# A change to a kernel

A Trainium2 kernel in raw Bass. Each change is traced through the code before it is run; then its result is given, and at the end why.

## The inputs

From the reference program:

~~~python
D_MODEL = 2048
BATCH = 1
SEQ = 256
DEPTH = 1
N_MIXERS = 3
D_FF = 4 * D_MODEL
D_PLE = 256
NORM_EPS = 1e-6
LN_EPS = 1e-5
NEG = -1e30
NSA_HEADS = 16
NSA_KV_HEADS = 4
NSA_HPG = NSA_HEADS // NSA_KV_HEADS
NSA_HEAD_DIM = D_MODEL // NSA_HEADS
NSA_CMP_LEN = 32
NSA_CMP_STRIDE = 16
NSA_CMP_HIDDEN = NSA_HEAD_DIM
NSA_SEL_LEN = 64
NSA_SEL_TOPK = 16
NSA_SEL_LOCAL = 2
NSA_WINDOW = 512
NSA_Q_BLOCK = 32
NSA_FORCE = 1e9
NSA_IN_WIDTH = NSA_HEADS * NSA_HEAD_DIM + 6 * NSA_KV_HEADS * NSA_HEAD_DIM + 3 * NSA_HEADS
CONV_WIDTH = 31
CONV_INNER = D_MODEL
GLA_HEADS = 4
GLA_DK = D_MODEL // 2 // GLA_HEADS
GLA_DV = D_MODEL // GLA_HEADS
GLA_GATE_RANK = 16
GLA_GATE_NORM = 16.0
GLA_CHUNK = 64
GLA_IN_WIDTH = 2 * GLA_HEADS * GLA_DK + 2 * GLA_HEADS * GLA_DV + GLA_GATE_RANK
N_MIXERS_2 = 4
HEAD_DIM = 64
N_HEADS = D_MODEL // HEAD_DIM
N_KV_HEADS = N_HEADS // 4
GQA_GROUP = N_HEADS // N_KV_HEADS
WINDOW = 128
Q_BLOCK = 128
DIFF_HEADS = D_MODEL // (2 * HEAD_DIM)
def setup_inputs(seed=0):
    out = dict(first_inputs(seed))
    for name, value in second_inputs(seed + 1).items():
        if name != "x":
            out[name + "_2"] = value
    return out
def setup_inputs(seed=0):
    import zlib
    import numpy as np
    out = dict(_drawn_inputs(seed))
    spreads = {}
    factors = {'norm_mix': 6.166,
     'norm_ffn': 9.225,
     'norm_ple': 200.0,
     'nsa_cmp_pos_k': 22.749,
     'nsa_cmp_pos_v': 35.265,
     'swa_sinks_2': 3.333,
     'p': 8.0,
     'ple_w_proj': 8.0,
     'ple_w_gate': 8.0}
    for name, (base, spread) in spreads.items():
        noise = np.random.default_rng([zlib.crc32(name.encode()), seed]).standard_normal(out[name].shape)
        drawn = base * np.exp(spread * noise) if base else spread * noise
        out[name] = __import__('jax').numpy.asarray(drawn.astype(out[name].dtype))
    for name, factor in factors.items():
        out[name] = (out[name] * factor).astype(out[name].dtype)
    return out
~~~

## The kernel

This version passes the check below. Parts that the changes do not touch are left out, as marked.

~~~python
from contextlib import ExitStack
import numpy as np
P = 128
S = 256
D = 2048
DT = D // P
QT = S // P
EPS = 1e-6
NEG = -1e30
HEADS, KVG, HPG = 16, 4, 4
CL, CS = 32, 16
NCMP = (S - CL) // CS + 1
NPAD = 32
# ... lines 14 to 16 left out
CH = 16
# ... lines 18 to 29 left out
WIDE = 4 * P
# ... lines 31 to 46 left out
PB, UB, ZB = {}, {}, {}
# ... lines 48 to 51 left out
    PB[_name], UB[_name], ZB[_name] = _p, _u, _z
# ... lines 53 to 70 left out
PO, NPAR = columns([("g_mix", DT), ("g_ffn", DT), ("g_ple", DT), ("g_fin", DT), ("g0", DT), ("g1", DT), ("g2", DT),
# ... lines 72 to 122 left out
def program(nc, xT, pT, wstream, consts, setup, params, grows, xrows, out):
# ... lines 124 to 130 left out
    with ExitStack() as ctx:
# ... lines 132 to 139 left out
        A = sb("A", [P, DT, 2, S], FR)
        H = sb("H", [P, CH, 2, S], FR)
# ... lines 142 to 185 left out
        xN = x[:, :, :].rearrange("p a b -> p (a b)").rearrange("p (t d) -> p t d", t=QT)
# ... lines 187 to 209 left out
        def gain(name, t):
            return par[:, ds(PO[name][0] + t, 1)]
# ... lines 212 to 219 left out
        z_ready = sem("z_ready")
        z_used = sem("z_used")
# ... lines 222 to 247 left out
        in_xr, wo_sq, wo_turned, wo_hi, a1_ready = (sem(n) for n in ("in_xr", "wo_sq", "wo_turned", "wo_hi", "a1_ready"))
# ... lines 249 to 251 left out
        fd_sq, fd_turned, fd_hi, a2_ready = (sem(n) for n in ("fd_sq", "fd_turned", "fd_hi", "a2_ready"))
# ... lines 253 to 276 left out
        def nsa_product(t, e0, e):
            i, cols = (e - e0) // 2, with_cmp(t, e0, e) + (t + 1) * P
# ... lines 279 to 302 left out
        def _(sp):
            g1 = PO["g_mix"][1]
            sp.dma_start(raw[:, 0, 0:WIDE], wstream[0, :, 0:WIDE]).then_inc(half_landed, 16)
            sp.dma_start(raw[:, 0, WIDE:], wstream[0, :, WIDE:]).then_inc(raw_landed[0], 16)
# ... lines 307 to 322 left out
            for t in range(QT):
                for f in range(4):
                    sp.wait_ge(fin_out, 4 * t + f + 1)
                    w = slice(f * WIDE, f * WIDE + WIDE)
                    sp.dma_start(out[:, t, w], xN[:, t, w]).then_inc(out_done, 16)
            sp.wait_ge(out_done, 16 * 4 * QT)
        @block.tensor
        def _(pe):
            pe.sem_inc(piece_used, SLOTS)
            def units(p, p0, u, u0, n, K, moving, ready=None, between={}, narrow=False, banks=4, mixed=0, free=None, begin=0, halved=(), **first):
                blocks = order(n, K, mixed, **first)
                for q in range(begin, len(blocks) // BLK):
# ... lines 335 to 341 left out
                    def arrive(j, k):
# ... lines 343 to 346 left out
                        if ready and j == 0:
                            pe.wait_ge(*ready(k))
                    def cols(i):
# ... lines 350 to 391 left out
            def rows_group(p, p0, u, u0, K, src, ready=None, between={}, upper=False):
                for t in range(QT):
                    if not upper:
                        pe.wait_ge(z_ready, u + t + 1)
                for k in range(K):
                    if ready:
                        pe.wait_ge(*ready(k))
                    if k % 2 == 0:
                        pe.wait_ge(lo_ready, p + (k // 2 + 1))
                    s, w = (p0 + k // 2) % SLOTS, slice(k % 2 * WIDE, k % 2 * WIDE + WIDE)
                    for t in range(QT):
                        tok = slice(t * P, t * P + P)
                        bank = psum[(u0 + t) % 4 + (4 if upper else 0)]
                        nc.tensor.matmul(bank[:, :], src[:, k, 0, tok], whi[:, s, w], start=(k == 0), stop=False)
                        nc.tensor.matmul(bank[:, :], src[:, k, 0, tok], wlo[:, s, w], start=False, stop=False)
                        last = nc.tensor.matmul(bank[:, :], src[:, k, 1, tok], whi[:, s, w], start=False, stop=(k == K - 1))
                    if k % 2 == 1:
                        last.then_inc(piece_used, 1)
                        if k // 2 in between:
                            between[k // 2]()
            def turn_rows(f, lo_done, turned):
                if f:
                    pe.wait_ge(lo_done, 4 * f)
                for d in range(4):
# ... lines 416 to 418 left out
                    last.then_inc(turned, 1)
# ... lines 420 to 434 left out
            def natural(p, u, src, between={}, pitch=1, ready=None, banks=None):
                for k in range(DT):
# ... lines 437 to 441 left out
                    if ready:
                        pe.wait_ge(*ready(k))
# ... lines 444 to 457 left out
            def nsa_scores(n):
# ... lines 459 to 462 left out
                pe.wait_ge(z_used, 4 + ZB["q"] + 4 * g + (2 if n % 3 == 0 else 4))
# ... lines 464 to 473 left out
            def nsa_turn(n):
                _, t, _, _, probs = nsa_block(n)
                pe.wait_ge(nsa["scaled"], n + 1)
                for b in range(2):
# ... lines 478 to 482 left out
                    last.then_inc(nsa["turned"], 1)
# ... lines 484 to 511 left out
            def cmp_turn(g):
                pe.wait_ge(cp_ready, g + 1)
                for t in range(QT):
# ... lines 515 to 517 left out
                    last.then_inc(nsa["turned"], 1)
# ... lines 519 to 567 left out
            natural(PB["cv"] + 1, UB["cv"] + 2, A, {2 * i: lambda i=i: compress(i) for i in range(2 * CL // BLK)}, pitch=2)
# ... lines 569 to 577 left out
            for k in range(DT):
                w = slice(k * 3 * HEADS, (k + 1) * 3 * HEADS)
                if k:
                    nc.tensor.matmul(bank[:, 0:S], wlo[:, s, w], A[:, k, 0, :], start=False, stop=False)
                last = nc.tensor.matmul(bank, whi[:, s, w], A[:, k, :, :], start=(k == 0), stop=(k == DT - 1))
                if not k:
                    nc.tensor.matmul(bank[:, 0:S], wlo[:, s, w], A[:, k, 0, :], start=False, stop=False)
            last.then_inc(gate_sum, 1)
            wk, wv = slice(DT * 3 * HEADS, DT * 3 * HEADS + P), slice(DT * 3 * HEADS + P, DT * 3 * HEADS + 2 * P)
# ... lines 587 to 600 left out
            def turn_gates():
                pe.wait_ge(z_used, 4 + ZB["misc"] + 1)
# ... lines 603 to 607 left out
            units(PB["q"], PB["q"], UB["q"], UB["q"], 16, DT, lambda j, k: A[:, k, :, :], banks=2,
                  between={q: lambda q=q: nsa_after(q) if q else turn_gates() for q in range(32)})
            def turn_wo(f):
                pe.wait_ge(z_ready, 4 + UB["wo"] + 2 * f + 2)
                turn_rows(f, a1_ready, wo_turned)
            def wo_piece(i, f, h):
                p = PB["wo"] + i
                pe.wait_ge(lo_ready, p + 1)
                for k in range(2 * h, 2 * h + 2):
                    w = slice(k % 2 * WIDE, k % 2 * WIDE + WIDE)
                    for t in range(QT):
                        tok = slice(t * P, t * P + P)
                        bank = psum[(UB["wo"] + 2 * f + t) % 4]
                        nc.tensor.matmul(bank[:, :], H[:, k, 0, tok], whi[:, p % SLOTS, w], start=(k == 0), stop=False)
                        nc.tensor.matmul(bank[:, :], H[:, k, 0, tok], wlo[:, p % SLOTS, w], start=False, stop=False)
                        last = nc.tensor.matmul(bank[:, :], H[:, k, 1, tok], whi[:, p % SLOTS, w], start=False, stop=(k == DT - 1))
                last.then_inc(piece_used, 1)
            pe.wait_ge(z_ready, 4 + UB["wo"])
            for i, (f, h) in enumerate(WO_FIRST):
                if (f, h) == (1, 0):
                    pe.wait_ge(nsa["shift"], NBLOCK)
                pe.wait_ge(nsa["o_ready"], h // 2 * 2 + 2)
# ... lines 630 to 637 stand in the diff
                      lambda j, k: A[:, k, :, :], lambda k: (a1_ready, k + 1), **more)
            def chunk(c, first=0):
                _, fd, o = chunk_at(c)
                with pe.Fori(first, 4) as it:
                    hidden(c, it)
                def down(it, f, **more):
                    rows_group(o * 64 + it * 16 + (PB[fd] + 8 * f), PB[fd] + 8 * f, o * 24 + it * 4 + (UB[fd] + 2 * f), UB[fd] + 2 * f, CH, H,
# ... lines 645 to 651 stand in the diff
                            down(it, f)
            def turn_fd(f):
                pe.wait_ge(z_ready, 4 + UB["fd3"] + 2 * f + 2)
                turn_rows(f, a2_ready, fd_turned)
            hidden(0, 0, mixed=1, between={0: lambda: turn_wo(3), NORM_AT["ff0"]: lambda: spread_rs(1)})
            chunk(0, 1)
            with pe.Fori(1, FF_CHUNKS - 1) as c:
                chunk(c)
            pe.wait_ge(p_ready, 2)
            for f in range(4):
                rows_group(PB["proj"] + f, PB["proj"] + f, UB["proj"] + 2 * f, UB["proj"] + 2 * f, 2, pA, upper=(f >= 2))
# ... lines 663 to 666 left out
            for f in range(4):
                rows_group(PB["gate"] + 8 * f, PB["gate"] + 8 * f, UB["gate"] + 2 * f, UB["gate"] + 2 * f, DT, A,
                           lambda k: (a2_ready, k + 1), {3: lambda: turn_gate(f - 1)} if f else {0: lambda: turn_fd(3)})
            natural(PB["v2"], UB["v2"], H, {5: lambda: turn_gate(3)}, ready=lambda k: (a3_ready, k + 1))
            units(PB["k2"], PB["k2"], UB["k2"], UB["k2"], 4, DT, lambda j, k: H[:, k, :, :],
                  between={NORM_AT["k2"]: lambda: spread_rs(2)})
            def swa_scores(n):
# ... lines 674 to 677 left out
                pe.wait_ge(z_used, 4 + ZB["q2"] + 4 * g + (2 if n % 3 == 0 else 4))
# ... lines 679 to 685 left out
            def swa_turn(n):
                _, t, _, _, probs = swa_block(n)
                pe.wait_ge(swa["scaled"], n + 1)
                for b in range(2):
# ... lines 690 to 694 left out
                    last.then_inc(swa["turned"], 1)
# ... lines 696 to 871 left out
        def _(dve):
            V = nc.vector
            dve.sem_inc(z_ready, UB["kv"] + 4)
            def split_lo(i, s):
                dve.wait_ge(hi_ready, i + 1)
                V.tensor_tensor(wlo[:, s, :], raw[:, s, :], whi[:, s, :].bitcast(F32), ALU.subtract).then_inc(lo_ready, 1)
            def body(p, p0, u, u0, zu, z0, n, K, late=None, lag=1, skip=0, short=0, between={}, dst=None, direct=None, add=False,
# ... lines 879 to 881 left out
                for q in range(LEAD, count + max(AHEAD, LEAD + lag)):
# ... lines 883 to 893 left out
                    for j in at.get(q - LEAD, []):
# ... lines 895 to 899 left out
                        if not dst:
                            dve.wait_ge(z_used, zu + (j + 1))
                        if add:
                            steps(V.tensor_tensor(dst(j), dst(j), bank[:, 0:S], ALU.add))
                            V.tensor_tensor(dst(j), dst(j), bank[:, S:2 * S], ALU.add).then_inc(z_ready, 1)
                            continue
                        V.tensor_reduce(dst(j) if dst else z[:, (z0 + j) % 4, :],
                                        bank[:, :].rearrange("p (h c) -> p c h", h=2), AX, ALU.add).then_inc(z_ready, 1)
            steps = Steps(dve, sum_step)
            def rsqrt(dst, var, n):
                dve.wait_ge(root_ready, n)
                steps(V.reciprocal(dst, dst))
                steps(V.scalar_tensor_tensor(var, var, -0.5, dst, ALU.mult, ALU.mult))
                steps(V.tensor_tensor(var, var, dst, ALU.mult))
                return V.scalar_tensor_tensor(dst, var, 1.5, dst, ALU.add, ALU.mult)
# ... lines 915 to 932 left out
            def norm(dst, n):
# ... lines 934 to 936 left out
                return rsqrt(dst, acc[:, :], n)
# ... lines 938 to 941 left out
            def column_norm(var, ssq_of, dst, n):
# ... lines 943 to 945 left out
                return rsqrt(dst, var, n)
# ... lines 947 to 961 left out
                    f, done = divmod(q - LEAD + 1, per)
                    if f and f <= groups and done == 0:
                        dve.wait_ge(piece_used, p + (SLOTS + q - LEAD + 1))
                        evac(f - 1)
            def tiles_lo(dst, name, f, hi_sem, ready):
                for d in range(4 * f, 4 * f + 4):
# ... lines 968 to 973 stand in the diff
            def values_lo(b, t, bank):
                dve.wait_ge(v_high, b * QT + t + 1)
                return V.scalar_tensor_tensor(vlo[:, b, t, :, :], bank.rearrange("p (g d) -> p g d", g=KVG), rcol[:, t:t + 1],
                                              vT[:, b * QT + t, :].bitcast(F32).rearrange("p (g d) -> p g d", g=KVG),
                                              ALU.mult, ALU.subtract)
            def take_values(pieces, u, v0, col):
# ... lines 980 to 994 left out
            def nsa_maxima(n):
                g, t, e0, e1, _ = nsa_block(n)
                c = slice(8 * t + e0, 8 * t + e1)
                if n >= 3:
                    dve.wait_ge(nsa["turned"], 2 * turn_of(n - 3) + 2)
# ... lines 1000 to 1018 left out
            def nsa_pt_lo(n):
                for b in range(2):
                    dve.wait_ge(nsa["pt_hi"], 2 * n + b + 1)
                    V.tensor_tensor(turned_to(b, 1), psum[6 + b][:, :], turned_to(b, 0).bitcast(F32),
                                    ALU.subtract).then_inc(nsa["pt_high" if b else "pt_low"], 1)
            def nsa_lo(n):
                g, t, _, _, _ = nsa_block(n)
                dve.wait_ge(nsa["o_hi"], 2 * g + 2 - t)
                V.tensor_tensor(swa_out(H, n, 1), psum[4 + t][:, :].rearrange("p (r q) -> p r q", r=HPG),
                                swa_out(H, n, 0).bitcast(F32), ALU.subtract).then_inc(nsa["o_ready"], 1)
            def cmp_shift(g):
# ... lines 1030 to 1036 left out
                V.tensor_tensor(cprob[:, :, :, :], cprob[:, :, :, :], cs[:, 0, :, :].unsqueeze(3).to_broadcast([P, QT, HPG, CS]),
                                ALU.subtract).then_inc(c_shift, 1)
            def cmp_probs(g):
# ... lines 1040 to 1047 left out
                if g:
                    dve.wait_ge(nsa["turned"], 2 * (4 * g - 4 + CMP_TURN) + 2)
# ... lines 1050 to 1053 left out
            def cmp_lo(g):
                for i, t in enumerate((1, 0)):
                    dve.wait_ge(pc_hi, 2 * g + i + 1)
                    dst = pcT[NPAD:2 * NPAD, t, :, :]
                    V.tensor_tensor(dst, psum[6 + t][NPAD:2 * NPAD, :].rearrange("p (r q) -> p r q", r=HPG), dst.bitcast(F32),
                                    ALU.subtract).then_inc(nsa["pt_high" if t else "pt_low"], 1)
            dve.wait_ge(in_g, 16)
            def half_split_lo(h, ready):
                w = slice(h * WIDE, h * WIDE + WIDE)
                V.tensor_tensor(wlo[:, 0, w], raw[:, 0, w], whi[:, 0, w].bitcast(F32), ALU.subtract).then_inc(ready, 1)
            for i in range(BLK + AHEAD):
                for t in (2 * i, 2 * i + 1) if i < BLK else ():
                    dve.wait_ge(x0_hi, t + 1)
                    V.scalar_tensor_tensor(A[:, t, 1, :], x[:, t, :], gain("g_mix", t), A[:, t, 0, :].bitcast(F32), ALU.mult,
                                           ALU.subtract).then_inc(a0_ready, 1)
# ... lines 1069 to 1087 left out
            def blocks_c(b, pos):
                dve.wait_ge(z_used, 4 + ZB["kv"] + 4 * b + 4)
# ... lines 1090 to 1095 left out
            def blocks_lo(b):
                dve.wait_ge(blk_hi, b + 1)
                dve.wait_ge(blk_step, 8 * b + 8)
                V.tensor_tensor(blks[:, b, :, 1, :], blkf[:, :, :, :].rearrange("p l g n -> p l (g n)"),
                                blks[:, b, :, 0, :].bitcast(F32), ALU.subtract).then_inc(blk_ready, 1)
# ... lines 1101 to 1126 left out
            def hidden_lo():
                for b in range(2):
                    dve.wait_ge(ch_hi, b + 1)
                    V.tensor_tensor(pA[:, b, 1, 0:P].rearrange("p (g n) -> p g n", g=KVG)[:, :, 0:NCMP],
                                    ch[:, b * 64:b * 64 + NB].rearrange("p (g n) -> p g n", g=KVG),
                                    pA[:, b, 0, 0:P].rearrange("p (g n) -> p g n", g=KVG)[:, :, 0:NCMP].bitcast(F32),
                                    ALU.subtract).then_inc(h1_ready, 1)
# ... lines 1134 to 1139 left out
            dve.wait_ge(z_used, ZB["misc"] + 1)
            V.tensor_reduce(z[0:3 * HEADS, ZB["misc"] % 4, :], psum[u % 4][0:3 * HEADS, :].rearrange("p (h c) -> p c h", h=2),
# ... lines 1142 to 1151 left out
            V.tensor_tensor(vcmp[2 * NPAD:NROW, :, :], vc, vcmp[0:NPAD, :, :].bitcast(F32), ALU.subtract).then_inc(vcmp_ready, 1)
# ... lines 1153 to 1156 left out
            def wo_in(f):
                dve.wait_ge(in_xr, 16)
                for t in range(QT):
                    w = slice(f * WIDE, f * WIDE + WIDE)
                    V.tensor_tensor(xN[:, t, w], xN[:, t, w], psum[(UB["wo"] + 2 * f + t) % 4][:, :], ALU.add).then_inc(z_ready, 1)
            p = PB["q"]
            for i in range(ATT_PIECES + 2):
# ... lines 1164 to 1182 left out
                if i < 32 and i % 2:
                    j = i // 2
                    dve.wait_ge(piece_used, p + SLOTS + i + 1)
                    dve.wait_ge(z_used, ZB["q"] + j + 1)
                    V.tensor_reduce(z[:, (ZB["q"] + j) % 4, :], psum[(UB["q"] + j % 2) % 4][:, :].rearrange("p (h c) -> p c h", h=2),
                                    AX, ALU.add).then_inc(z_ready, 1)
                for f in range(2):
# ... lines 1190 to 1199 stand in the diff
                diagonal(nrs)
            def hidden(c, it, **more):
                ff, _, o = chunk_at(c)
                body(o * 64 + it * 8 + PB[ff], PB[ff], o * 24 + it * 4 + UB[ff], UB[ff], c * 16 + it * 4 + ZB["ff0"], ZB["ff0"],
                     4, DT, **more)
            def chunk(c, first=0):
                _, fd, o = chunk_at(c)
                with dve.Fori(first, 4) as it:
                    hidden(c, it)
                def fd_in(it, f):
                    for t in range(QT):
# ... lines 1211 to 1223 stand in the diff
                V.tensor_tensor(pA[:, k, 1, :], tC[:, k, :], pA[:, k, 0, :].bitcast(F32), ALU.subtract).then_inc(p_ready, 1)
            chunk(0, 1)
            with dve.Fori(1, FF_CHUNKS - 1) as c:
                chunk(c)
            def proj_in(f):
                if f:
                    dve.wait_ge(z_ready, 4 + UB["proj"] + 2 * f)
                V.tensor_copy(yN[:, 0, f * WIDE:f * WIDE + WIDE], psum[(UB["proj"] + 2 * f) % 4 + f // 2 * 4][:, :]).then_inc(z_ready, 1)
# ... lines 1232 to 1237 left out
            def gate_in(f):
                w = slice(f * WIDE, f * WIDE + WIDE)
                for t in range(QT):
                    dve.wait_ge(z_ready, 4 + UB["gate"] + 2 * f + t + 1)
                    steps(V.tensor_tensor(sig[:, t, :], sig[:, t, :], yN[:, t, w], ALU.mult))
                    V.tensor_tensor(yN[:, t, w], xN[:, t, w], sig[:, t, :], ALU.add).then_inc(ple_x, 1)
                    dve.wait_ge(ple_x, 2 * f + t + 1)
                    V.tensor_tensor(xN[:, t, w], yN[:, t, w], gfrow[:, w], ALU.mult).then_inc(ple_gain, 1)
            def gate_lo(f):
                tiles_lo(H, "g0", f, ple_hi, a3_ready)
            dve.wait_ge(in_gf, 16)
            rows_body(PB["gate"], PB["gate"], 8, 4, gate_in,
                      {2: lambda: fd_lo(3), 3: norm_gate, **{8 * f + 5: lambda f=f: gate_lo(f - 1) for f in range(1, 4)}})
# ... lines 1251 to 1265 left out
            body(PB["k2"], PB["k2"], UB["k2"], UB["k2"], ZB["k2"], ZB["k2"], 4, DT, between={NORM_AT["k2"]: rows_k2})
            st = Steps(dve, swa["step"])
            def swa_maxima(n):
# ... lines 1269 to 1273 left out
                if n >= 3:
                    dve.wait_ge(swa["turned"], 2 * n - 4)
# ... lines 1276 to 1283 left out
                V.tensor_tensor(esk[:, c], sink, mx[:, c], ALU.subtract).then_inc(swa["sinkdiff"], 1)
# ... lines 1285 to 1291 left out
            def swa_copy(n):
                dve.wait_ge(swa["turned"], 2 * n + 2)
                V.tensor_copy(swa_turned_to(n, 1), psum[7][:, :].rearrange("p (e q) -> p e q", e=4)).then_inc(swa["pt_dve"], 1)
            def swa_lo(n):
                g, t, _, _, _ = swa_block(n)
                dve.wait_ge(swa["o_hi"], 2 * g + 2 - t)
                V.tensor_tensor(swa_out(A, n, 1), psum[4 + t][:, :].rearrange("p (r q) -> p r q", r=HPG),
                                swa_out(A, n, 0).bitcast(F32), ALU.subtract).then_inc(swa["o_ready"], 1)
# ... lines 1300 to 1305 left out
            for i in range(ATT_PIECES + 2):
# ... lines 1307 to 1316 left out
                if i < 32 and i % 2:
                    j = i // 2
                    dve.wait_ge(piece_used, p + SLOTS + i + 1)
                    dve.wait_ge(z_used, ZB["q2"] + j + 1)
# ... lines 1321 to 1340 left out
            def post_add(t, f):
# ... lines 1342 to 1344 left out
                V.scalar_tensor_tensor(xN[:, t, w], yN[:, t, w], frs[:, t:t + 1], xN[:, t, w], ALU.mult, ALU.add).then_inc(post_x, 1)
            def post_lo(d):
                dve.wait_ge(post_hi, d + 1)
                V.scalar_tensor_tensor(A[:, d, 1, :], psum[4 + d % 4][:, 0:S], gain("g2", d),
                                       A[:, d, 0, :].bitcast(F32), ALU.mult, ALU.subtract).then_inc(a4_ready, 1)
# ... lines 1350 to 1352 left out
            def post_lo_half(d, t):
                tok = slice(t * P, t * P + P)
                dve.wait_ge(post_hi if t else post_half_hi, d + 1)
                V.scalar_tensor_tensor(A[:, d, 1, tok], psum[4 + d][:, tok], gain("g2", d),
                                       A[:, d, 0, tok].bitcast(F32), ALU.mult, ALU.subtract).then_inc(a4_ready if t else post_half_lo, 1)
# ... lines 1358 to 1391 left out
            for c, n in enumerate(CHUNKS2):
# ... lines 1393 to 1399 left out
                def down2_in(it, f):
                    for t in range(QT):
                        dst = yN[:, t, ds((it * 2 + f) * WIDE, WIDE)]
                        bank = psum[(UB[dn] + 2 * f + t) % 4][:, :]
                        if c == 0:
                            V.tensor_copy(dst, bank).then_inc(z_ready, 1)
                        else:
                            V.tensor_tensor(dst, dst, bank, ALU.add).then_inc(z_ready, 1)
# ... lines 1408 to 1426 left out
            for t in range(QT):
                c = slice(t, t + 1)
                w = slice(3 * WIDE, 4 * WIDE)
# ... lines 1430 to 1441 left out
                for f in range(4):
                    w = slice(f * WIDE, f * WIDE + WIDE)
                    V.scalar_tensor_tensor(xN[:, t, w], lastg[:, t, :] if f == 3 else yN[:, t, w], frs[:, c], xN[:, t, w],
                                           ALU.mult, ALU.add).then_inc(fin_out, 1)
        @block.scalar
        def _(act):
            C = nc.scalar
            def warm(function):
                C.activation(scratch[:, :], ones[:, 0:1], function)
            def split_hi(i, s, lap):
                act.wait_ge(raw_landed[s], lap)
                act.wait_ge(piece_used, i + 1)
                C.copy(whi[:, s, :], raw[:, s, :]).then_inc(hi_ready, 1)
# ... lines 1455 to 1475 left out
                for q in range(LEAD, pieces + AHEAD):
                    if AHEAD <= q < pieces + AHEAD - short:
                        split(p, p0, q, pieces, it)
                    if q - LEAD in between:
                        between[q - LEAD]()
            def tiles_hi(dst, name, f, turned, hi_sem):
# ... lines 1482 to 1487 stand in the diff
                    if i >= 2:
                        act.wait_ge(sq_sem, i - 1)
                    C.activation(gjunk[:, t, :], src[:, t, f * WIDE:f * WIDE + WIDE], ACT.Square,
                                 accum_out=out_ssq[:, t, f:f + 1]).then_inc(sq_sem, 1)
            def load_bias(m):
                windows = bass.AP(tensor=bias_rows, offset=4 * m * RB + 1, ap=[[1, P], [RB, 4], [1, 2 * P]])
                act.dma_start(bias[:, m % 4, :, :] if m % 4 < 3 else pAf, windows).then_inc(bias_in[m % 4], 16)
            def nsa_exp(n):
                _, t, e0, e1, _ = nsa_block(n)
                act.wait_ge(nsa["shift"], n + 1)
                for e in range(e0, e1):
                    i = 8 * t + e
                    last = C.activation(nsa_probs(n, e), nsa_probs(n, e), ACT.Exp, bias=nmx[:, i:i + 1],
                                        accum_out=sums[:, i:i + 1])
                last.then_inc(nsa["exp"], 1)
            def nsa_pt_hi(n):
                for b in range(2):
                    act.wait_ge(nsa["turned"], 2 * turn_of(n) + b + 1)
                    C.copy(turned_to(b, 0), psum[6 + b][:, :]).then_inc(nsa["pt_hi"], 1)
            def nsa_hi(n):
                g, t, _, _, _ = nsa_block(n)
                act.wait_ge(nsa["o_done"], 2 * g + 2 - t)
                C.copy(swa_out(H, n, 0), psum[4 + t][:, :].rearrange("p (r q) -> p r q", r=HPG)).then_inc(nsa["o_hi"], 1)
            def cmp_exp(g):
                act.wait_ge(c_shift, g + 1)
                C.activation(cprob[:, :, :, :], cprob[:, :, :, :], ACT.Exp).then_inc(c_exp, 1)
            def cmp_hi(g):
                act.wait_ge(nsa["turned"], 2 * (4 * g + CMP_TURN) + 2)
                for t in (1, 0):
                    C.copy(pcT[:, t, :, :], psum[6 + t][0:NROW, :].rearrange("p (r q) -> p r q", r=HPG)).then_inc(pc_hi, 1)
            def root(n, dst, var=acc[:, :]):
                act.wait_ge(var_ready, n)
                C.activation(dst, var, ACT.Sqrt).then_inc(root_ready, 1)
            def root_of_last(t, n, sq_sem):
                act.wait_ge(var_ready, n)
                act.wait_ge(sq_sem, 7 + t)
                C.activation(frs[:, t:t + 1], ssq[:, t, 3:4], ACT.Sqrt, bias=pvar[:, t:t + 1], scale=1.0 / D).then_inc(root_ready, 1)
# ... lines 1525 to 1531 left out
            for i in range(BLK + AHEAD):
                if i < BLK:
                    act.wait_ge(in_x[i], 16)
                    for t in (2 * i, 2 * i + 1):
                        C.activation(A[:, t, 0, :], x[:, t, :], ACT.Copy, scale=gain("g_mix", t)).then_inc(x0_hi, 1)
                        if t == 0:
                            act.wait_ge(half_landed, 16)
                            C.copy(whi[:, 0, 0:WIDE], raw[:, 0, 0:WIDE]).then_inc(half_hi, 1)
                if i == 0:
                    act.wait_ge(raw_landed[0], 16)
                    C.copy(whi[:, 0, WIDE:], raw[:, 0, WIDE:]).then_inc(hi_ready, 1)
                else:
                    split(0, 0, i, 0, 0)
                for b in (2 * (i - BLK), 2 * (i - BLK) + 1) if BLK <= i < BLK + 4 else ():
                    C.activation(y[:, 2 * b:2 * b + 2, :], x[:, 2 * b:2 * b + 2, :], ACT.Square).then_inc(x0_sq, 1)
            act.wait_ge(in_c, 16)
            def project(st, it, **more):
                body(it * 8 + PB[st], PB[st], it, 4, DT, **more)
# ... lines 1550 to 1552 left out
            act.wait_ge(a0_ready, DT)
            act.wait_ge(x0_sq, BLK)
            act.dma_start(x[:, :, :].rearrange("p a b -> p (a b)"), xrows).then_inc(in_xr, 16)
            def blocks_hi(b):
                act.wait_ge(blk_step, 8 * b + 8)
                C.copy(blks[:, b, :, 0, :], blkf[:, :, :, :].rearrange("p l g n -> p l (g n)")).then_inc(blk_hi, 1)
# ... lines 1559 to 1565 left out
            for b in range(2):
                last = C.activation(csig[:, b * 64:b * 64 + NB], psum[6][:, b * 64:b * 64 + NB], ACT.Sigmoid)
# ... lines 1568 to 1570 left out
            for b in range(2):
                C.copy(pA[:, b, 0, 0:P].rearrange("p (g n) -> p g n", g=KVG)[:, :, 0:NCMP],
# ... lines 1573 to 1575 left out
            for i in range(ATT_PIECES + 2):
# ... lines 1577 to 1580 left out
                if i == 2:
                    act.wait_ge(gates_turned, 1)
                    C.activation(gts[:, :, :], psum[7][:, 0:QT * 3 * HEADS].rearrange("p (t c) -> p t c", t=QT),
# ... lines 1584 to 1604 left out
                    cmp_exp(g)
                for n in nsa_due("exp", i):
                    nsa_exp(n)
                if i == 44:
                    act.dma_start(tC[:, 0:2, :], pT).then_inc(in_p, 16)
                    act.dma_start(gfrow, grows[0].partition_broadcast(P)).then_inc(in_gf, 16)
            def wo_squares(f):
# ... lines 1612 to 1618 stand in the diff
            def hidden(c, it, **more):
                ff, _, o = chunk_at(c)
                def relu_squared(j):
                    i = c * 16 + it * 4 + j
                    act.wait_ge(z_used, c * 16 + it * 4 + (4 + ZB["ff0"] + j + 1))
                    C.activation(tA[:, j, :], zr[:, j, :], ACT.Relu).then_inc(ff_relu, 1)
                    act.wait_ge(ff_relu, i + 1)
                    C.activation(part(H, it * 4 + j, 0), tA[:, j, :], ACT.Square).then_inc(ff_hi, 1)
                body(o * 64 + it * 8 + PB[ff], PB[ff], o * 8 + it, 4, DT, relu_squared, **more)
# ... lines 1628 to 1631 left out
                if isinstance(c, int) and c:
                    rows_body(PB[fd], PB[fd], 0, 32, {**{8 * f: lambda f=f: fd_squares(f - 1) for f in range(1, 4)},
                                                      **{8 * f + 3: lambda f=f: fd_hi_of(f - 1) for f in range(1, 4)}})
                else:
                    with act.Fori(0, 2) as it:
                        rows_body(o * 64 + it * 16 + PB[fd], PB[fd], o * 4 + it, 16)
            def fd_squares(f):
# ... lines 1639 to 1645 stand in the diff
                C.copy(pA[:, k, 0, :], tC[:, k, :]).then_inc(p_hi, 1)
            chunk(0, 1)
            with act.Fori(1, FF_CHUNKS - 1) as c:
                chunk(c)
            def proj_in(f):
                act.wait_ge(z_ready, 4 + UB["proj"] + 2 * f + 1)
                C.copy(yN[:, 1, f * WIDE:f * WIDE + WIDE], psum[(UB["proj"] + 2 * f + 1) % 4 + f // 2 * 4][:, :]).then_inc(z_ready, 1)
            rows_body(PB["proj"], PB["proj"], 0, 4, {f: lambda f=f: proj_in(f) for f in range(4)})
            chunk(FF_CHUNKS - 1)
            def gate_sigmoid(f):
# ... lines 1656 to 1659 left out
                for t in range(QT):
                    C.activation(sig[:, t, :], psum[(UB["gate"] + 2 * f + t) % 4][:, :], ACT.Sigmoid,
                                 scale=nrs[:, t:t + 1]).then_inc(z_ready, 1)
            def gate_squares(f):
# ... lines 1664 to 1666 left out
                squares(xN, f, ssqB, ple_sq, 2, 4)
            def gate_hi(f):
                tiles_hi(H, "g0", f, ple_turned, ple_hi)
# ... lines 1670 to 1685 left out
            body(PB["k2"], PB["k2"], 0, 4, DT)
# ... lines 1687 to 1690 left out
            def swa_exp(n):
# ... lines 1692 to 1697 left out
                for e in range(e0, e1):
                    i = 8 * t + e
                    last = C.activation(probs[:, e - e0, :], probs[:, e - e0, :], ACT.Exp, bias=nmx[:, i:i + 1],
# ... lines 1701 to 1703 left out
                C.activation(esk[:, c], esk[:, c], ACT.Exp).then_inc(swa["sinkexp"], 1)
            def swa_copy(n):
                act.wait_ge(swa["turned"], 2 * n + 1)
                C.copy(swa_turned_to(n, 0), psum[6][:, :].rearrange("p (e q) -> p e q", e=4)).then_inc(swa["pt_act"], 1)
            def swa_hi(n):
                g, t, _, _, _ = swa_block(n)
                act.wait_ge(swa["o_done"], 2 * g + 2 - t)
                C.copy(swa_out(A, n, 0), psum[4 + t][:, :].rearrange("p (r q) -> p r q", r=HPG)).then_inc(swa["o_hi"], 1)
            def square(t, f):
# ... lines 1713 to 1718 left out
                C.activation(junk[:, t, :], psum[(UB["wo2"] + 2 * f + t) % 4][:, :], ACT.Square, accum_out=ssq[:, t, f:f + 1]).then_inc(wo2_sq, 1)
            def square_x(t, f):
# ... lines 1721 to 1724 left out
                C.activation(junk[:, i % 2, :], xN[:, t, f * WIDE:f * WIDE + WIDE], ACT.Square, accum_out=xssq[:, t, f:f + 1]).then_inc(post_sq, 1)
            def post_hi_of(d):
                act.wait_ge(post_turned, d + 1)
                C.activation(A[:, d, 0, :], psum[4 + d % 4][:, 0:S], ACT.Copy, scale=gain("g2", d)).then_inc(post_hi, 1)
            warm(ACT.Exp)
            for i in range(ATT_PIECES + 2):
# ... lines 1731 to 1738 left out
                if i == 38:
                    act.wait_ge(swa["turned"], 2 * NBLOCK)
# ... lines 1741 to 1746 left out
            for i in range(13):
# ... lines 1748 to 1752 left out
                if 3 <= i < 11:
                    t, w = i % QT, slice((i - 3) // QT * WIDE, (i - 3) // QT * WIDE + WIDE)
                    C.activation(xN[:, t, w], xN[:, t, w], ACT.Copy, scale=rs3c[:, t:t + 1]).then_inc(x_scaled, 1)
# ... lines 1756 to 1761 left out
            def post_hi_half(d, t):
                tok = slice(t * P, t * P + P)
                act.wait_ge(post_turned if t else half_turned, d + 1)
                C.activation(A[:, d, 0, tok], psum[4 + d][:, tok], ACT.Copy, scale=gain("g2", d)).then_inc(post_hi if t else post_half_hi, 1)
# ... lines 1766 to 1784 left out
            for c, n in enumerate(CHUNKS2):
                up, dn = f"up{c}", f"dn{c}"
                def tap(j):
                    act.wait_ge(z_used, 4 + ZB[up] + j + 1)
                    C.activation(c0[:, j % 2, :], ub[:, j % 4, 0:S], ACT.Copy,
                                 scale=par[:, ds(PO["conv"][0] + 3 * (2 * t0 + j), 1)]).then_inc(up_c0, 1)
                def tail(j):
                    if j % 2 == 0:
                        act.wait_ge(up_conv, 2 * t0 + j + 1)
                        C.activation(tC[:, j % 4, :], tB[:, j % 4, :], ACT.Sigmoid).then_inc(up_sig, 1)
                    else:
                        act.wait_ge(up_h, t0 + j // 2 + 1)
                        C.copy(part(H, j // 2, 0), zr[:, j % 4, :]).then_inc(up_hi, 1)
# ... lines 1798 to 1823 left out
        def _(pool):
            G = nc.gpsimd
            pool.sem_inc(z_used, 4)
            G.memset(ones[:, :], 1.0).then_inc(ones_set, 1)
            def take(u, z0, j, fn):
                pool.wait_ge(z_ready, u + (4 + j + 1))
                fn(z[:, (z0 + j) % 4, :]).then_inc(z_used, 1)
# ... lines 1831 to 1840 left out
            for b in range(2):
                with pool.Fori(0, 2) as it:
                    for j in range(4):
                        dst = kvc if b == 0 else keys
# ... lines 1845 to 1866 left out
            def chunk(c):
                ff, fd, o = chunk_at(c)
                with pool.Fori(0, 4) as it:
                    for j in range(4):
# ... lines 1871 to 1876 left out
                        G.tensor_tensor(part(H, it * 4 + j, 1), tB[:, j, :], part(H, it * 4 + j, 0).bitcast(F32),
                                        ALU.subtract).then_inc(ff_ready, 1)
# ... lines 1879 to 1899 left out
            for c, n in enumerate(CHUNKS2):
# ... lines 1901 to 1912 left out
                def product_lo(i):
                    pool.wait_ge(up_h, t0 + i + 1)
                    pool.wait_ge(up_hi, t0 + i + 1)
                    G.tensor_tensor(part(H, i, 1), zr[:, 2 * i % 4 + 1, :], part(H, i, 0).bitcast(F32), ALU.subtract).then_inc(up_ready, 1)
# ... lines 1917 to 1943 left out
def kernel(**inp):
# ... lines 1945 to 1953 left out
    def rows(w):
# ... lines 1955 to 1977 left out
    up, down = a["ffn_w_up_2"][0], a["ffn_w_down_2"][0]
# ... lines 1979 to 2021 left out
~~~

## The check

Each version is built for the chip and then run in the instruction-level simulator with its race detector on. The run must end, and the outputs must be finite and agree with the reference within bounds. A version can fail by a data race, a semaphore race, a deadlock, NaN or inf, wrong values, a read of memory that it has not written, or a refusal by the build. The simulator fills memory that was never written with NaN and refuses most reads of bytes that still belong to an earlier tile.

## Change 1, to the kernel above

~~~diff
--- before.py
+++ after.py
@@ -630,8 +630,7 @@
                 wo_piece(i, f, h)
                 nsa_after(32 + i)
             for f in range(2, 4):
-                rows_group(PB["wo"] + 8 * f, PB["wo"] + 8 * f, UB["wo"] + 2 * f, UB["wo"] + 2 * f, DT, H,
-                           between={2: lambda: turn_wo(2)} if f == 3 else {1: lambda: turn_wo(0), 4: lambda: turn_wo(1)})
+                rows_group(PB["wo"] + 8 * f, PB["wo"] + 8 * f, UB["wo"] + 2 * f, UB["wo"] + 2 * f, DT, H)
             def hidden(c, it, **more):
                 ff, _, o = chunk_at(c)
                 units(o * 64 + it * 8 + PB[ff], PB[ff], o * 24 + it * 4 + UB[ff], UB[ff], 4, DT,
@@ -645,7 +644,7 @@
                                lambda k: (ff_ready, c * CH + (k + 1)), **more)
                 if isinstance(c, int) and c:
                     for f in range(4):
-                        down(f // 2, f % 2, between={2: lambda: turn_fd(f - 1)} if f else {})
+                        down(f // 2, f % 2)
                 else:
                     with pe.Fori(0, 2) as it:
                         for f in range(2):
@@ -968,6 +967,18 @@
                     dve.wait_ge(hi_sem, d + 1)
                     V.scalar_tensor_tensor(dst[:, d, 1, :], psum[4 + d % 4][:, 0:S], gain(name, d), dst[:, d, 0, :].bitcast(F32),
                                            ALU.mult, ALU.subtract).then_inc(ready, 1)
+            def turn_quarters(f, i0, turned):
+                for i in (i0, i0 + 1):
+                    rows = xN[32 * i:32 * i + 32, :, f * WIDE:f * WIDE + WIDE].rearrange("p t (d c) -> p d t c", c=P)
+                    for j in range(4):
+                        cols = z[32 * j:32 * j + 32, :, :].rearrange("p d (t c) -> p d t c", t=QT)
+                        last = V.transpose(cols[:, :, :, 32 * i:32 * i + 32], rows[:, :, :, 32 * j:32 * j + 32])
+                    last.then_inc(turned, 1)
+            def turned_lo(dst, name, f, hi_sem, ready):
+                for d in range(4 * f, 4 * f + 4):
+                    dve.wait_ge(hi_sem, d + 1)
+                    V.scalar_tensor_tensor(dst[:, d, 1, :], z[:, d % 4, :], gain(name, d), dst[:, d, 0, :].bitcast(F32),
+                                           ALU.mult, ALU.subtract).then_inc(ready, 1)
             def first_values():
                 for t in range(QT):
                     V.tensor_scalar(vT[:, t, :], psum[FIRST_BANKS[t]][:, :], rcol[:, t:t + 1], None, ALU.mult).then_inc(v_high, 1)
@@ -1190,10 +1201,23 @@
                     if i == 32 + WO_FIRST.index((f, 7)) + 1:
                         dve.wait_ge(piece_used, p + SLOTS + i)
                         wo_in(f)
+            def wo_turn(f, i0):
+                if i0 == 0:
+                    dve.wait_ge(z_ready, 4 + UB["wo"] + 2 * f + 2)
+                if f == 0:
+                    dve.wait_ge(z_used, 4 + ZB["wo"])
+                elif i0 == 0:
+                    dve.wait_ge(a1_ready, 4 * f)
+                turn_quarters(f, i0, wo_turned)
             def wo_lo(f):
-                tiles_lo(A, "g_ffn", f, wo_hi, a1_ready)
+                if f < 3:
+                    turned_lo(A, "g_ffn", f, wo_hi, a1_ready)
+                else:
+                    tiles_lo(A, "g_ffn", f, wo_hi, a1_ready)
             rows_body(PB["wo"] + 16, PB["wo"] + 16, 8, 2, lambda f: wo_in(f + 2),
-                      {3: lambda: wo_lo(0), 6: lambda: wo_lo(1), 12: lambda: wo_lo(2)})
+                      {0: lambda: wo_turn(0, 0), 1: lambda: wo_turn(0, 2), 3: lambda: wo_lo(0), 4: lambda: wo_turn(1, 0),
+                       5: lambda: wo_turn(1, 2), 6: lambda: wo_lo(1), 9: lambda: wo_turn(2, 0), 10: lambda: wo_turn(2, 2),
+                       12: lambda: wo_lo(2)})
             def norm_ff():
                 dve.wait_ge(wo_sq, 8)
                 steps(column_norm(nvar, ssqA, nrs, 2))
@@ -1211,13 +1235,25 @@
                         dst = xN[:, t, ds((it * 2 + f) * WIDE, WIDE)]
                         V.tensor_tensor(dst, dst, psum[(UB[fd] + 2 * f + t) % 4][:, :], ALU.add).then_inc(z_ready, 1)
                 if isinstance(c, int) and c:
+                    turns = {8 * f + 8 + i: lambda f=f, i=i: fd_turn(f, 2 * i) for f in range(3) for i in range(2)}
                     rows_body(PB[fd], PB[fd], 8, 4, lambda f: fd_in(f // 2, f % 2),
-                              {8 * f + 4: lambda f=f: fd_lo(f - 1) for f in range(1, 4)})
+                              {**turns, **{8 * f + 4: lambda f=f: fd_lo(f - 1) for f in range(1, 4)}})
                 else:
                     with dve.Fori(0, 2) as it:
                         rows_body(o * 64 + it * 16 + PB[fd], PB[fd], 8, 2, lambda f: fd_in(it, f))
+            def fd_turn(f, i0):
+                if i0 == 0:
+                    dve.wait_ge(z_ready, 4 + UB["fd3"] + 2 * f + 2)
+                if f == 0:
+                    dve.wait_ge(z_used, 4 + ZB["fd3"])
+                elif i0 == 0:
+                    dve.wait_ge(a2_ready, 4 * f)
+                turn_quarters(f, i0, fd_turned)
             def fd_lo(f):
-                tiles_lo(A, "g_ple", f, fd_hi, a2_ready)
+                if f < 3:
+                    turned_lo(A, "g_ple", f, fd_hi, a2_ready)
+                else:
+                    tiles_lo(A, "g_ple", f, fd_hi, a2_ready)
             hidden(0, 0, mixed=1, between={1: lambda: wo_lo(3), 2: norm_ff, NORM_AT["ff0"]: lambda: take_rs(2, 0)})
             for k in range(2):
                 dve.wait_ge(p_hi, k + 1)
@@ -1482,6 +1518,10 @@
                 for d in range(4 * f, 4 * f + 4):
                     act.wait_ge(turned, d + 1)
                     C.activation(dst[:, d, 0, :], psum[4 + d % 4][:, 0:S], ACT.Copy, scale=gain(name, d)).then_inc(hi_sem, 1)
+            def turned_hi(dst, name, f, turned, hi_sem):
+                act.wait_ge(turned, 4 * f + 4)
+                for d in range(4 * f, 4 * f + 4):
+                    C.activation(dst[:, d, 0, :], z[:, d % 4, :], ACT.Copy, scale=gain(name, d)).then_inc(hi_sem, 1)
             def squares(src, f, out_ssq, sq_sem, i0=0, per=QT):
                 for t in range(QT):
                     i = i0 + per * f + t
@@ -1612,7 +1652,10 @@
                 act.wait_ge(z_ready, 4 + UB["wo"] + 2 * f + 2)
                 squares(xN, f, ssqA, wo_sq)
             def wo_hi_of(f):
-                tiles_hi(A, "g_ffn", f, wo_turned, wo_hi)
+                if f < 3:
+                    turned_hi(A, "g_ffn", f, wo_turned, wo_hi)
+                else:
+                    tiles_hi(A, "g_ffn", f, wo_turned, wo_hi)
             rows_body(PB["wo"] + 16, PB["wo"] + 16, 0, 16, {
                 0: lambda: wo_squares(0), 1: lambda: wo_squares(1), 2: lambda: wo_hi_of(0), 5: lambda: wo_hi_of(1),
                 8: lambda: wo_squares(2), 11: lambda: wo_hi_of(2)})
@@ -1639,7 +1682,10 @@
                 act.wait_ge(z_ready, 4 + UB["fd3"] + 2 * f + 2)
                 squares(xN, f, ssqA, fd_sq)
             def fd_hi_of(f):
-                tiles_hi(A, "g_ple", f, fd_turned, fd_hi)
+                if f < 3:
+                    turned_hi(A, "g_ple", f, fd_turned, fd_hi)
+                else:
+                    tiles_hi(A, "g_ple", f, fd_turned, fd_hi)
             hidden(0, 0, mixed=1, between={0: lambda: wo_squares(3), 1: lambda: wo_hi_of(3), 2: lambda: root(2, nrs, nvar)})
             act.wait_ge(in_p, 16)
             for k in range(2):
~~~

### Trace

1. The hunks, in order.
- PE, wo rows_group for f = 2, 3: drops the calls turn_wo(0), (1), (2), which wrote PSUM banks 4 to 7 and incremented wo_turned.
- PE, last chunk: drops turn_fd(0..2), likewise with fd_turned.
- DVE: adds turn_quarters (xN to z by 32x32 transposes, increments `turned`) and turned_lo (reads z).
- DVE: adds wo_turn; wo_lo(0..2) reads z, wo_lo(3) still reads PSUM; new positions in rows_body.
- DVE: adds fd_turn and its positions 8, 9, 16, 17, 24, 25; fd_lo alike.
- ACT: adds turned_hi (reads z), used by wo_hi_of and fd_hi_of for f < 3.

2. Does the transpose place the values correctly? xN is [P, 2, 2048]: token on the partition, t selects the half. `rows` for i takes partitions 32i..32i+31 and views 512 columns as [p, d=4, t=2, c=128]. `cols` for j takes z partitions 32j..32j+31, viewed as [p, d=4, t=2, c=128].
For i=1, j=2, d=3, t=1, the input block is tokens 128+32..63, features f*512+384+64..95. The output is partitions 64..95, slot 3, columns 128+32..63. That is feature 64+r of tile 4f+3 at token 160+s, the layout that psum[4+d%4][:, 0:S] had. Over i = 0..3 and j = 0..3 all 128 partitions and 256 columns of all four slots are written, so no unwritten byte is read.

3. Is the instruction legal? The Trainium skill's VectorE page gives a DVE transpose of 32x32 blocks from SBUF to SBUF. Input and output are both [32, 4, 2, 32], each innermost run is one block, and each operand steps partitions in dim 0 only. The input's d and t steps are 128 and 2048 elements, so three free dims. There is one input, so the clause about two inputs in different quadrants does not apply. The dtypes of x and z are declared in left-out lines; both are read without a bitcast beside float32 views, which fits float32 for both. How the builder takes a transpose with three free dims is not printed, and this remains a residual doubt.

4. Are the wo counts right? turn_quarters increments once per i, two per call, so four per f: 4, 8, 12 after f = 0, 1, 2. turned_hi waits 4f+4, that is 4, 8, 12. For f = 3 PE's turn_rows increments once per d, giving 13..16, and tiles_hi waits d+1 = 13..16. Could PE's increments mix with those of DVE? PE executes `pe.wait_ge(lo_done, 4 * f)` with a1_ready >= 12, which DVE reaches only after all twelve of its increments. Each wait has one set of increments that can meet it.

5. Is there a cycle in the wo phase? DVE position 0 waits z_ready for wo_in(0), and position 4 for wo_in(1); both run in the attention loop, before this rows_body. Positions 0 and 1 raise wo_turned to 4. ACT position 2 then produces wo_hi 1..4, and DVE position 3 consumes them, a1_ready = 4. Position 4 waits a1_ready 4; positions 4, 5 raise wo_turned to 8; ACT position 5 and DVE position 6 follow, a1_ready = 8.
wo_in(2) comes when q-LEAD+1 = 8, position 7, so position 9's wait for z_ready 4+UB+6 is met; positions 9, 10 give 12, ACT 11, DVE 12. While ACT blocks at position 5 for wo_turned 8, it has already issued its split of that iteration, so DVE's split_lo at position 5 can go on if the two loops advance alike; DVE's split line here is left out. Up to hidden(0, 0), PE has no wait on wo_turned or a1_ready.

6. Can the first turn overwrite a z slot still being read? z is read by pool's `take`, whose instruction increments z_used. `dve.wait_ge(z_used, 4 + ZB["wo"])` adds the initial 4 to every slot allotted before wo. The q columns and misc are counted there, and the hidden code waits the same count plus more (4+ZB["ff0"]+j+1), so the value is reachable. The name exists, since ZB gets every _name that PB and UB get.

7. Later overwrites of z: turn f=1 waits a1_ready >= 4. Those increments are DVE's own reads of z, each after `dve.wait_ge(hi_sem, d + 1)`, so ACT's reads are finished too. After f = 2, hidden(0, 0) writes z. Its bank comes from PE, which had to meet (a1_ready, k+1) for all 16 k, hence after every turned_lo.

8. DVE reads z after DVE wrote it. The VectorE page warns that its DRAIN does not make a same-engine read-after-write safe. The path here is transpose, wo_turned, ACT, wo_hi, DVE wait, read: a semaphore chain closes it. Does an increment on the j=3 transpose cover j=0..2? The PSUM page states that VectorE queues are strict FIFO, and the pass relies on completion following it. xN read after wo_in: `wait_ge(z_ready, ...)` in wo_turn with i0 == 0, and i0 = 2 follows it.

9. ACT's writes of A used to be ordered behind PE by PE's own turn. Is that lost? For wo, A was last read by PE in the q units. DVE waits piece_used before wo_in(0), z_ready follows, and then wo_turned reaches ACT. TensorE matmuls complete in program order, per the Trainium skill's TensorE page, so the later piece implies the earlier reads. The chain survives through DVE.

10. PSUM banks 4..7 for turn_wo(3). Their previous users are the attention turns and outputs. DVE's nsa_lo and nsa_pt_lo wait for ACT's o_hi and pt_hi before reading, and cmp_lo for pc_hi; all come before a1_ready 12. PE's overwrite is therefore ordered without the removed turns.

11. The fd phase. turns keys: f=0 gives 8, 9; f=1 gives 16, 17; f=2 gives 24, 25; fd_lo stands at 12, 20, 28, so no key collides. fd_in(f) falls at positions 7, 15, 23, each before its turn. ACT: squares at 8, 16, 24, hi at 11, 19, 27. fd_turned reaches 4, 8, 12 in time, and a2_ready 4 and 8 come from positions 12 and 20 before positions 16 and 24.
`z_used >= 4 + ZB["fd3"]` covers the last ff3 columns, which pool takes in chunk 3. A's last reads by hidden in chunk 3 precede the fd3 pieces behind fd_in(0), so ACT's A writes stay ordered.

12. turn_fd(3) in the gate group sits at k//2 = 0 and waits a2_ready 12, supplied by fd_lo(2) at position 28. Banks 4..7 were last used by the upper proj groups, whose copies increment z_ready, below the total that turn_fd waits for. The closures `f=f, i=i` bind properly, and fd_turn is defined before chunk is called.

13. Might another name share z's bytes, such as gjunk, zr or sig? Their declarations are left out, so this stays open. The printed waits treat zr as pool's separate output.

14. Weighing: no printed line fails. The riskiest new access is the first transpose into z over pool's readers, closed by `dve.wait_ge(z_used, 4 + ZB["wo"])`; the next is the z reread, closed by the wo_hi wait. What remains is the unseen aliasing and the builder's treatment of the transpose shape. The forecast is a pass.

Verdict before the run: it passes the check (chance of passing: 80 in 100).

### Result

The version passed the check. It also gave the right result on a Trainium2 chip.

## Why change 1 passed

A near version failed with a data race:

~~~text
RaceCondition: Single-core race (core 0)
WRITE(z) without proper synchronization with prior op READ(z) which is DVE instruction #488, but this WRITE is only synchronized with DVE instructions through #485.
Prior Instruction I-8961 : DVE TensorScalarPtr wait:S[wo_hi]>=1 out=[dt.float32r@A_set+256:[[8192, 128], [1, 256]]] in=[dt.float32@z_set:[[1024, 128], [1, 256]], dt.float32@par_set+16:[[488, 128], [1, 1]], dt.float32@A_set:[[8192, 128], [1, 256]]] op0=AluOpType.mult reverse0=False op1=AluOpType.subtract reverse1=False apply_transpose=False is_tensor_scalar_addr=False is_scalar_tensor_tensor=True is_tensor_tensor_scan=False negate_second_output=False  update:S[a1_ready]++1
[cut]
~~~

From that version to this one:

~~~diff
--- before.py
+++ after.py
@@ -1207,4 +1207,6 @@
                 if f == 0:
                     dve.wait_ge(z_used, 4 + ZB["wo"])
+                elif i0 == 0:
+                    dve.wait_ge(a1_ready, 4 * f)
                 turn_quarters(f, i0, wo_turned)
             def wo_lo(f):
@@ -1245,4 +1247,6 @@
                 if f == 0:
                     dve.wait_ge(z_used, 4 + ZB["fd3"])
+                elif i0 == 0:
+                    dve.wait_ge(a2_ready, 4 * f)
                 turn_quarters(f, i0, fd_turned)
             def fd_lo(f):
~~~

The weak point is reuse of `z` within the turns. `wo_turn(1, 0)` at position 4 writes half the columns of each of the four slots of `z` that `wo_lo(0)`, at position 3, has just read on the same engine. The line `dve.wait_ge(a1_ready, 4 * f)` keeps it right: each of the four reads in `turned_lo` increments `a1_ready`, so the value 4 means all four are complete. Each read follows `dve.wait_ge(hi_sem, d + 1)`, so ACT's reads are covered too.

The near version lacks exactly this wait. Its message names READ(z) as DVE #488, which waits `S[wo_hi]>=1`, writes `A_set+256` and updates `a1_ready`: the read of d = 0 in `wo_lo(0)`. The WRITE is synchronized only through #485. Its identity is cut; likely it is a transpose of `wo_turn(1, 0)`.

The rule comes from the message: on DVE, issue order alone does not order a later write behind an earlier read; a semaphore wait or an explicit drain must. The VectorE page warns of same-engine read-after-write only, and the PSUM page calls the queue strict FIFO; no chip run of the near version is shown, so whether it does harm there is open. The twin line with `a2_ready` guards the fd turns the same way; the near run stopped before them. At f = 0 the `z_used` waits cover pool's readers.

The trace in hindsight. The forecast was right. Step 7 decided it, by tying the f = 1 turn to `a1_ready >= 4` and from there to both DVE's and ACT's reads of `z`; step 11 placed the `a2_ready` counts 4 and 8 before positions 16 and 24, without repeating the argument about the reads.

The pass settles the doubt of step 3 about the transpose with three free dims, and that of step 13 about other names sharing the bytes of `z`, as far as the race detector saw; the chip run also gave the right result.

Steps 5, 6 and 13 rested partly on left-out lines: the split loops, the table behind `ZB`, and the declarations. Step 8 relied on completion following FIFO order.

To carry over. When a transpose moves onto the engine that also reads the result, and its buffer is reused for the next group, check that the overwrite waits on a semaphore incremented by the last reads, even reads by the same engine.
